# A change to a kernel

A Trainium2 kernel in raw Bass. Each change is traced through the code before it is run; then its result is given, and at the end why.

## The inputs

From the reference program:

~~~python
D_MODEL = 1024
BATCH = 1
SEQ = 256
DEPTH = 1
MEM_TOKENS = 256
EPS = 1e-6
MLA_HEADS = 8
MLA_NOPE = 64
MLA_ROPE = 32
MLA_V = 64
MLA_Q_RANK = 256
MLA_KV_RANK = 128
ROPE_BASE = 10000.0
Q_BLOCK = 128
HY_WIDTH = D_MODEL - MLA_HEADS * MLA_V
HY_ORDER = 2
HY_DIRS = 2
HY_BANDS = 16
HY_EMB = 1 + 2 * HY_BANDS
HY_FFN = 64
HY_TARGET = 1e-2
HY_FAST_PCT = 0.3
HY_SLOW_PCT = 1.5
OFF_Q = 0
OFF_KV = OFF_Q + MLA_Q_RANK
OFF_KR = OFF_KV + MLA_KV_RANK
OFF_HY = OFF_KR + MLA_ROPE
IN_COLS = OFF_HY + 3 * HY_WIDTH
MEM_HEADS = 4
MEM_HEAD_DIM = D_MODEL // MEM_HEADS
N_GROUPS = 4
EXPERTS_PER_GROUP = 8
TOP_K_IN_GROUP = 2
D_EXPERT = 256
D_MIX = D_MODEL
D_LRU = D_MIX // 2
D_ATTN = D_MIX - D_LRU
N_LRU_BLOCKS = 8
LRU_BLOCK = D_LRU // N_LRU_BLOCKS
CONV_WIDTH = 4
LRU_C = 8.0
N_HEADS = 8
HEAD_DIM = D_ATTN // N_HEADS
MOBA_BLOCK = 256
MOBA_TOPK = 3
Q_CHUNK = 32
REL_BUCKETS = 32
REL_MAX_DIST = 128
N_EXPERTS = N_GROUPS * EXPERTS_PER_GROUP
EXPERT_TOPK = 2
MOE_ROWS = 128
N_MOD = 6
def setup_inputs(seed=0):
    out = dict(first_inputs(seed))
    for name, value in second_inputs(seed + 1).items():
        if name != "x":
            out[name + "_2"] = value
    return out
def setup_inputs(seed=0):
    import zlib
    import numpy as np
    out = dict(_drawn_inputs(seed))
    spreads = {}
    factors = {'q_norm_g': 2.975,
     'hy_freq': 5.737,
     'attn_out_g': 3.166,
     'hy_out_g': 2.954,
     'cross_norm_g': 8.0,
     'mem_norm_g': 5.685,
     'ffn_norm_g': 3.702,
     'b_route_group': 7.656,
     'b_route_expert': 4.25,
     'final_norm_g': 20.798,
     'b_ada_2': 3.617,
     'conv_b_2': 8.0,
     'w_gate_a_2': 3.259,
     'b_gate_a_2': 64.0,
     'b_gate_x_2': 23.312,
     'rel_bias_2': 2.814,
     'norm_lru_g_2': 94.589,
     'norm_attn_g_2': 79.118,
     'ln1_b_2': 2.69,
     'b_router_group_2': 38.42,
     'b_router_expert_2': 60.756,
     'ln2_b_2': 2.76}
    for name, (base, spread) in spreads.items():
        noise = np.random.default_rng([zlib.crc32(name.encode()), seed]).standard_normal(out[name].shape)
        drawn = base * np.exp(spread * noise) if base else spread * noise
        out[name] = __import__('jax').numpy.asarray(drawn.astype(out[name].dtype))
    for name, factor in factors.items():
        out[name] = (out[name] * factor).astype(out[name].dtype)
    return out
~~~

## The kernel

This version passes the check below. Parts that the changes do not touch are left out, as marked.

~~~python
import itertools
from contextlib import ExitStack
import concourse.bass as bass
import numpy as np
from concourse import mybir
F32 = mybir.dt.float32
F32R = mybir.dt.float32r
I32 = mybir.dt.int32
ALU = mybir.AluOpType
ACT = mybir.ActivationFunctionType
AXX = mybir.AxisListType.X
P = 128
S = 256
D = 1024
KD = D // P
# ... lines 16 to 24 left out
NE = G * EPG
FE = 256
NPAIR = 2 * S
WIN = {1: 32, 2: 64}
PAD = 64
SORTED = NPAIR + PAD
NX = {b: NPAIR // w for b, w in WIN.items()}
XSTART, XEXPERT, XCOUNT, XRANK = NE, NE + 16, NE + 32, NE + 40
RING = 4
# ... lines 34 to 73 left out
    put("iota", np.tile(np.arange(NPAIR), (P, 1)))
# ... lines 75 to 88 left out
    scale = (NOPE + ROPE) ** -0.5
# ... lines 90 to 201 left out
def two_blocks(nc, A, out):
    ctx = ExitStack()
    with ctx:
# ... lines 205 to 207 left out
        def sem(name):
            if name not in made:
                made[name] = ctx.enter_context(nc.semaphore(name))
            return made[name]
# ... lines 212 to 238 left out
        def T(name, rows=P):
            return tab[0:rows, TAB_AT[name]:TAB_AT[name] + dict(TABS)[name]]
        def C(name, k=0, w=1, rows=P):
            return col[0:rows, COL_AT[name] + k:COL_AT[name] + k + w]
        ident, ones, stack = T("ident"), T("ones"), T("stack")
# ... lines 244 to 285 left out
        gu_sb = area(at, 512)
# ... lines 287 to 296 left out
        y_high, y_low, y_gated = area(at + 1024, 512), area(at + 1536, 512), area(KD * SORTED + NPAIR, 512)
        onto = {1: three(area(at + 2560, 512), 2), 2: three(area(KD * SORTED, 512), 2)}
        listed, listed_x = [area(at + 3072 + 64 * q, 64).rearrange("p (e c) -> p e c", c=2) for q in range(2)]
        hb_x = {b: three(area(at + 3456, 2 * w), 2) for b, w in WIN.items()}
        y_last, y_last_low = area(at + 5632, 512), area(at + 6144, 512)
        turn_x, cur = area(at + 3200, 64), three(area(at + 3296, 4), 2)
# ... lines 303 to 334 left out
        def full(last, stage, j=0):
            last.then_inc(sem(f"bank_full{place(stage, j)[0]}"), 1)
# ... lines 337 to 340 left out
        def free(last, stage, j=0):
# ... lines 342 to 353 left out
        def vacated(sp, i):
# ... lines 355 to 357 left out
            for b, m in enumerate(MOE_AT):
                if m <= prev < m + RUNG[b]:
                    sp.wait_ge(sem(f"down_done{b + 1}"), prev - m + 1 + (RUNG[b] < NE and prev - m >= RING))
# ... lines 361 to 365 left out
        def R(ap):
            return bass.AP(rounded[ap.tensor.name], ap.offset, ap.ap)
# ... lines 368 to 374 left out
        def high(act, name, chunks):
            arrived(act, name)
            for c in chunks:
# ... lines 378 to 385 left out
                nc.scalar.activation(R(h), w, ACT.Copy).then_inc(sem("w_high"), 1)
        def low(dve, name, chunks):
            for c in chunks:
                dve.wait_ge(sem("w_high"), chunks_to(name, c))
                w, h = part_at(name, c)
                nc.vector.tensor_tensor(R(w), w, R(h), ALU.subtract).then_inc(sem("w_low"), 1)
# ... lines 392 to 437 left out
        def _(sp):
# ... lines 439 to 441 left out
            def experts(b):
# ... lines 443 to 448 left out
                first = RING
                if b == 0:
                    first = 3 * RING
# ... lines 452 to 459 left out
                    for e in range(RING + 1, first):
# ... lines 461 to 464 left out
                        sp.wait_ge(sem("down_done1"), last_user + 1)
                        sp.dma_start(ring[:, slot(base + q), GU:SLOT], w[e, :, GU:SLOT]).then_inc(sem(f"slot_down{q}"), 16)
                with sp.Fori(first, NE - RING + 1, RING) as e0:
                    for r in range(RING):
# ... lines 469 to 471 left out
                        sp.wait_ge(sem(f"gu_done{b + 1}"), e0 + (r - RING + 1))
                        sp.dma_start(ring[:, s, 0:GU], src[:, 0:GU]).then_inc(sem(f"slot_full{s}"), 16)
                        sp.wait_ge(sem(f"down_done{b + 1}"), e0 + (r - RING + 1))
# ... lines 475 to 477 left out
                if b == 1:
# ... lines 479 to 482 left out
                    sp.wait_ge(sem("down_done2"), NE - RING + 1)
                    sp.dma_start(ring[:, slot(base), GU:SLOT], src[:, GU:SLOT]).then_inc(sem("slot_down0"), 16)
                n = sp.value_load(tabi[0:1, XCOUNT:XCOUNT + 1], min_val=0, max_val=NX[b + 1] - 1)
                sp.wait_ge(sem(f"down_done{b + 1}"), NE - RING + 2)
# ... lines 487 to 522 left out
        def _(pe):
# ... lines 524 to 602 left out
            def hyena_tok(third):
                for j in range(2):
                    ready(pe, f"hy{third}", j)
                for t in range(TT):
                    ps = take(pe, f"hyT{third}", t)
                    for i in range(4):
                        last = tr(ps[:, i * P:(i + 1) * P], conv_t[:, i, t * P:(t + 1) * P], ident)
# ... lines 610 to 657 left out
            def ada_col(i):
# ... lines 659 to 662 left out
                for a, n in enumerate(parts):
# ... lines 664 to 666 left out
                    if a + 1 < len(parts):
                        mm(ps[:, 256:512], ident, T("iota")[:, 0:256], start=True, stop=True)
# ... lines 669 to 683 left out
            for j, srcs in ((0, (lat[:, :, 0:P], lat[:, :, P:QR])), (1, (lat[:, :, QR:QR + KVR], krb))):
                ps = take(pe, "latT", j)
                for a, src in enumerate(srcs):
                    for t in range(TT):
                        last = tr(ps[:, a * S + t * P:a * S + (t + 1) * P], src[:, t, :], ident)
# ... lines 689 to 725 left out
            def probs_T(stage, src):
                ps = take(pe, stage)
                for kt in range(TT):
                    for t in range(TT):
                        last = tr(ps[:, kt * S + t * P:kt * S + (t + 1) * P], src[:, t, kt * P:(kt + 1) * P], ident)
# ... lines 731 to 765 left out
            for j in range(4):
                ps = take(pe, "mixT", j)
                src, c = (AO, 2 * j) if j < 2 else (Z, 2 * j - 4)
                for a in range(2):
                    for t in range(TT):
                        pe.wait_ge(sem("normed"), upto(NORMS, "ao_n" if j < 2 else "z_n", t))
                        last = tr(ps[:, a * S + t * P:a * S + (t + 1) * P], src[:, t, (c + a) * P:(c + a + 1) * P], ident)
# ... lines 773 to 818 left out
            def moe(b):
# ... lines 820 to 841 left out
                acc = {}
                def start_sum(js):
                    for j in js:
                        acc[j] = take(pe, f"sct{b}", j)
                        mm(acc[j][:, :], ident if b == 1 else alpha, X[:, j // 2, (j % 2) * 512:(j % 2 + 1) * 512],
# ... lines 847 to 857 left out
                mm(ps[:, 0:NE], T("tri"), M12[:, 0, :], start=True, stop=True)
                mm(ps[:, NE:2 * NE], T("tri"), M12[:, 1, :], start=True, stop=False)
# ... lines 860 to 865 left out
                def gather(k, t):
                    for i, x in enumerate((xn_high, xn_low)):
                        last = mm(gx[k][:, :], R(x[:, t, k * P:(k + 1) * P]), R(sel[:, t, :]),
# ... lines 869 to 891 left out
                gu_bank, guT_bank, d_bank, list_bank = expert_banks(b)
                wide, gu_sum, sg, hb, xwin = expert_tiles(b)
# ... lines 894 to 896 left out
                def gate_up(xw, w):
                    if b == 2:
                        for k in range(KD):
                            for g in range(2):
                                o = k % 4 * 512 + g * 256
                                last = mm(gu_bank[g * wide:(g + 1) * wide, 0:256], xw[:, k, :], w[k // 4][:, o:o + 256],
                                          start=k == 0, stop=k == KD - 1)
                        return last
                    for k in range(KD):
                        g = wide * (k % sides)
                        last = mm(gu_bank[g:g + wide, :], xw[:, k, :], w[k // 4][:, k % 4 * 512:(k % 4 + 1) * 512],
                                  start=k < sides, stop=k >= KD - sides)
                    return last
                def gu_T():
                    for c in range(4 if b == 1 else 2):
                        last = tr(guT_bank[:, c * P:(c + 1) * P], gu_sb[:, c * P:(c + 1) * P], ident)
                    return last
                def down(w, hb=hb, d_bank=d_bank):
                    for f in range(2):
                        for half in range(2):
                            o = f * D + half * 512
                            g = 64 * half + 32 * f * (b == 1)
# ... lines 919 to 949 stand in the diff
                    return (r - 1) % RING if b == 1 and not (isinstance(e, int) and e < RING) else r
                def gate_arrived(e, r):
                    if b == 1 and isinstance(e, int) and e == RING:
                        pe.wait_ge(sem("fifth_gu"), 32)
                        return fifth_gu
                    q = rung(e, r)
                    i = base + r - (b == 1 and not (isinstance(e, int) and e < RING))
                    pe.wait_ge(sem(f"slot_full{slot(base + q)}"), (e - r) * (16 // RING) + 16 * (i // RING + 1))
                    return halves(ring[:, slot(base + q), :])
                def down_arrived(e, r):
                    if b == 1 and isinstance(e, int) and e == RING:
                        pe.wait_ge(sem("fifth_down"), 16)
                        return fifth_down
                    q = rung(e, r)
                    ahead = 16 * (NE // RING - (q == RING - 1)) if b == 2 else 0
                    more = 0 if b == 1 and r == 0 and not (isinstance(e, int) and e < RING) else 16
                    pe.wait_ge(sem(f"slot_down{q}"), (e - r) * (16 // RING) + more + ahead)
                    return ring[:, slot(base + q), GU:SLOT]
                def step(e, r, first=()):
                    if 1 not in first:
                        if isinstance(e, int) and e == 1:
                            ready(pe, f"slots{b}")
                        pe.wait_ge(sem(f"gu_sb{b}"), e)
                        gu_T().then_inc(sem(f"guT_done{b}"), 1)
                        if isinstance(e, int) and e == NE:
                            pe.wait_ge(sem("extra_x2"), 1)
                            slot_lists(b, list_bank).then_inc(sem("list2"), 1)
# ... lines 977 to 983 stand in the diff
                        pe.wait_ge(sem(f"xwin{b}"), e)
                    gate_up(xsT[:, :, 0:wide] if first_window else xwin[:, r % 2], gate_arrived(e, r)).then_inc(sem(f"gu_done{b}"), 1)
# ... lines 986 to 1017 stand in the diff
                    with pe.Fori(0, n) as j:
                        w = ring[:, slot(base + b - 1), :]
                        pe.wait_ge(sem(f"extra_x{b}"), j + b)
# ... lines 1021 to 1026 stand in the diff
                            slot_lists(b, gu_bank)
                        gu_T().then_inc(sem(f"extra_gT{b}"), 1)
                        pe.wait_ge(sem(f"extra_h{b}"), j + 1)
# ... lines 1030 to 1043 stand in the diff
            transposed("uT", XN, KD, "xn_u")
            ada(11)
            channel_out("xl", ["win0"], HT, low_x, banks_of("uT"))
            ada_col(10)
            ada_col(11)
# ... lines 1049 to 1133 left out
            for h in range(H1):
                pe.wait_ge(sem("a_norm"), TT * (h + 1))
                ps = take(pe, f"aT{h}")
                for c in range(3):
                    last = tr(ps[:, c * P:(c + 1) * P], prob2[:, h % 2, c * P:(c + 1) * P], ident)
# ... lines 1139 to 1163 left out
        def _(act):
# ... lines 1165 to 1180 left out
            def channel_evac(stage, dst, n, scale, bias=None, even=0):
                for j in range(even, n, 2):
                    ps = got(act, stage, j)
                    for a in range(2):
                        k = 2 * j + a
                        src = ps[:, a * S:(a + 1) * S]
                        if scale is None:
                            last = A_(dst[:, k, :], src, ACT.Copy)
                        elif bias is None:
                            last = A_(dst[:, k, :], src, ACT.Copy, scale=scale(k))
# ... lines 1191 to 1205 left out
            def decays(n, ts):
                for t in ts:
                    for d in range(2):
# ... lines 1209 to 1212 left out
                        A_(env[:, i % 2, :], dec[:, c:c + HW], ACT.Exp, scale=T("negt")[:, t:t + 1]
                           ).then_inc(sem("env"), 1)
            def high_evac(stage, dst, n, scale, bias=None):
                for j in (range(n) if isinstance(n, int) else n):
                    ps = got(act, stage, j)
                    for a in range(2):
                        k = 2 * j + a
                        src = ps[:, a * S:(a + 1) * S]
                        if scale is None:
                            last = A_(R(dst[:, k, :]), src, ACT.Copy)
                        elif bias is None:
                            last = A_(R(dst[:, k, :]), src, ACT.Copy, scale=scale(k))
                        else:
                            last = A_(R(dst[:, k, :]), src, ACT.Identity, scale=scale(k), bias=bias(k))
                    last.then_inc(sem("x_high"), 1)
            def copies(stage, dsts):
                for j, dst in enumerate(dsts):
                    ps = got(act, stage, j)
                    free(A_(dst, ps[:, :], ACT.Copy), stage, j)
            def spectra(n):
                copies(f"sp{n}", [k_c[n][:, 0, :], k_c[n][:, 1, :], k_s[n][:, 0, :], k_s[n][:, 1, :], k_c0[n]])
            def ada_evac(i):
                ps = got(act, f"ada{i}")
                free(A_(ada_sum(i), ps[:, :], ACT.Copy), f"ada{i}")
# ... lines 1237 to 1274 left out
            A_(latTb[:, 0, :], ps[:, 0:S], ACT.Copy, scale=C("q_norm_g", 0))
            free(A_(latTb[:, 1, :], ps[:, S:2 * S], ACT.Copy, scale=C("q_norm_g", 1)), "latT", 0)
            ps = got(act, "latT", 1)
            A_(latTb[:, 2, :], ps[:, 0:S], ACT.Copy, scale=C("kv_norm_g"))
            free(A_(latTb[:, 3, :], ps[:, S:2 * S], ACT.Copy), "latT", 1)
# ... lines 1280 to 1283 left out
            for j in range(4):
                ps = got(act, "uk", j)
                free(A_(KT[0:NOPE, 2 * j:2 * j + 2, :], three(ps[0:NOPE, :], 2), ACT.Copy), "uk", j)
# ... lines 1287 to 1297 left out
            for h in range(H1):
# ... lines 1299 to 1305 left out
                free(A_(probT[:, h % 2, :, :], three(ps[:, :], TT), ACT.Copy), f"pT{h}")
# ... lines 1307 to 1327 left out
            A_(KM[:, 4, :], ps[:, 0:S], ACT.Copy)
            free(A_(KM[:, 5, :], ps[:, S:2 * S], ACT.Copy), "mk", 2)
            for u in range(2):
# ... lines 1331 to 1333 left out
                free(A_(VM[:, 0, u * 512:(u + 1) * 512], ps[:, :], ACT.Copy), "mv", 2 * u)
# ... lines 1335 to 1362 left out
            A_(QX[:, 4, :], ps[:, 0:S], ACT.Copy)
            free(A_(QX[:, 5, :], ps[:, S:2 * S], ACT.Copy), "mq", 2)
            link(A_(idle, eps_2, ACT.Exp))
            def x_out(h):
                ps = got(act, f"xv{h}")
                A_(R(oT[:, 2 * h:2 * h + 2, :]), three(ps[:, :], 2), ACT.Copy).then_inc(sem("x_high"), 1)
            for h in range(XH):
# ... lines 1370 to 1379 left out
                if h >= 1:
# ... lines 1381 to 1383 left out
                    free(A_(probT[:, (h - 1) % 2, :, :], three(ps[:, :], TT), ACT.Copy), f"xT{h - 1}")
            ps = got(act, f"xT{XH - 1}")
            got(act, f"xv{XH - 3}")
            free(A_(probT[:, (XH - 1) % 2, :, :], three(ps[:, :], TT), ACT.Copy), f"xT{XH - 1}")
# ... lines 1388 to 1400 left out
            def moe(b):
# ... lines 1402 to 1405 left out
                if b == 2:
                    A_(alpha, ident, ACT.Copy, scale=ALPHA).then_inc(sem("diag2"), 1)
                channel_evac(f"rT{b}", HT, 4, gain, shift)
                A_(R(xn_high[:, 0, :]), XN[:, 0, :], ACT.Copy).then_inc(sem("xn_high"), 1)
                ps = got(act, f"rt{b}")
                free(A_(turned, ps[:, 0:S], ACT.Copy), f"rt{b}")
                A_(R(xn_high[:, 1, :]), XN[:, 1, :], ACT.Copy).then_inc(sem("xn_high"), 1)
                if b == 2:
                    for k in range(KD):
                        last = A_(diag2[:, k, :], ident, ACT.Copy, scale=mod[:, 40 + k:41 + k])
# ... lines 1416 to 1420 left out
                if b == 2:
                    for j in range(2):
                        ps = got(act, "g2r", j)
                        rows = slice(64 * j, 64 * j + 64)
                        free(A_(g2half[rows, :], ps[rows, :], ACT.Copy), "g2r", j)
                for k in range(0, KD, 2):
                    ps = got(act, f"gx{b}", k)
                    if shift is None:
                        last = A_(xsT[:, k, 0:NPAIR], ps[:, :], ACT.Copy, scale=gain(k))
# ... lines 1430 to 1432 left out
                if b == 1:
                    ps = got(act, "bias")
                    free(A_(brow[0:H1, :], ps[0:H1, :], ACT.Copy), "bias")
                    ready(act, "bias")
                    act.dma_start(bias_rows, brow[0:H1, :]).then_inc(sem("bias_out"), 16)
                gu_bank, guT_bank, d_bank, list_bank = expert_banks(b)
                wide, gu_sum, sg, hb, xwin = expert_tiles(b)
# ... lines 1440 to 1444 left out
                def silu(e):
                    act.wait_ge(sem("gsum1" if b == 1 else "guT_done2"), e + 1)
                    gate_silu().then_inc(sem(f"silu{b}"), 1)
                def evac_gu(e, first=False):
                    act.wait_ge(sem(f"gu_done{b}"), e + 1)
                    if not first:
                        act.wait_ge(sem(f"guT_done{b}"), e)
                    A_(gu_sb[:, 0:gu_cols], gu_bank[:, 0:gu_cols], ACT.Copy).then_inc(sem(f"gu_sb{b}"), 1)
                def weigh(e, i):
                    if b == 1:
                        act.wait_ge(sem("cur1"), e + 1)
                        act.wait_ge(sem("down_done1"), e + 1)
                    else:
                        act.wait_ge(sem("y_gated2"), e + 1)
                    high_part(i).then_inc(sem(f"y_high{b}"), 1)
                def high_part(i):
                    if b == 1:
                        return A_(R(y_high), d_bank[:, :], ACT.Copy, scale=cur[:, i, 1:2])
                    return A_(R(y_high), y_gated, ACT.Copy)
                for e in range(RING):
                    if e >= 1:
                        silu(e - 1)
# ... lines 1467 to 1480 stand in the diff
                    weigh(NE - 1, 1)
                    act.wait_ge(sem("y_gated2"), NE + 1)
                    A_(R(y_last), y_gated, ACT.Copy).then_inc(sem("y_high2"), 1)
                with act.If(n > 0):
                    with act.Fori(0, n) as j:
                        act.wait_ge(sem(f"extra_gu{b}"), j + 1)
                        A_(gu_sb[:, 0:gu_cols], gu_bank[:, 0:gu_cols], ACT.Copy).then_inc(sem(f"extra_gs{b}"), 1)
                        act.wait_ge(sem("extra_sum1" if b == 1 else "extra_gT2"), j + 1)
                        gate_silu().then_inc(sem(f"extra_s{b}"), 1)
                        if b == 1:
                            act.wait_ge(sem("extra_down1"), j + 2)
                        else:
# ... lines 1493 to 1501 stand in the diff
                if j % 2:
                    act.wait_ge(sem("f_gain"), j)
                square(HTf[:, 1536:2048], ps[:, :], ssq_f[:, j:j + 1])
            act.wait_ge(sem("mean"), MEANS.index((0, 0)) + 1)
            link(A_(HTf[:, 0:1024], X[:, 0, :], ACT.Square, bias=mean_z[0, 0], accum_out=ssq_z[0, 0]))
# ... lines 1507 to 1513 left out
            act.wait_ge(sem("bias_out"), 16)
# ... lines 1515 to 1556 left out
            A_(th[:, :, :], th[:, :, :], ACT.Sqrt).then_inc(sem("mult"), 1)
# ... lines 1558 to 1572 left out
            def attention_out(i):
# ... lines 1574 to 1577 left out
                A_(R(aoT[:, i, :]), ps[:, 0:S], ACT.Copy, scale=C("norm_attn_g_2", i)).then_inc(sem("x_high"), 1)
            act.wait_ge(sem("lru_out"), 1)
            for i in range(4):
                A_(R(loT[:, i, :]), hh[:, i, :], ACT.Copy, scale=C("norm_lru_g_2", i)).then_inc(sem("lo_g"), 1)
# ... lines 1582 to 1620 left out
            for u in range(2):
                ps = got(act, "sct2", 2 + u)
                A_(behind[:, u, 0:512], ps[:, :], ACT.Copy, accum_out=z[:, u:u + 1]).then_inc(sem("squares"), 1)
            deviation_of(3, 0)
            act.wait_ge(sem("squares"), squared[0] + 2)
            link(A_(z[:, 2:3], z[:, 0:1], ACT.Copy, scale=-1.0 / D))
            A_(mean_z[3, 1], z[:, 1:2], ACT.Identity, scale=-1.0 / D, bias=z[:, 2:3]).then_inc(sem("mean"), 1)
            act.wait_ge(sem("mean"), MEANS.index((3, 1)) + 1)
            for u in range(2):
                ps = got(act, "sct2", 2 + u)
# ... lines 1631 to 1636 left out
        def _(dve):
# ... lines 1638 to 1645 left out
            def norm_done(tag):
                order.append(tag)
                assert tuple(order) == tuple(n for n, _ in NORMS[:len(order)])
# ... lines 1649 to 1660 left out
            def channel_evac(stage, dst, n, scale, bias=None, even=1):
                for j in range(even, n, 2):
                    ps = got(dve, stage, j)
                    for a in range(2):
                        k = 2 * j + a
                        src = ps[:, a * S:(a + 1) * S]
                        if scale is None:
                            last = V.tensor_copy(dst[:, k, :], src)
                        elif bias is None:
# ... lines 1670 to 1674 left out
            def low_evac(stage, hi, dst, n, scale, bias=None, early=True):
                if not early:
                    got(dve, stage, n - 1)
                for j in (range(n) if isinstance(n, int) else n):
# ... lines 1679 to 1681 left out
                    for a in range(2):
                        k = 2 * j + a
                        src = ps[:, a * S:(a + 1) * S]
                        if scale is None:
                            last = V.tensor_tensor(R(dst[:, k, :]), src, R(hi[:, k, :]), ALU.subtract)
                        elif bias is None:
                            last = V.scalar_tensor_tensor(out=R(dst[:, k, :]), in0=src, scalar=scale(k), in1=R(hi[:, k, :]),
                                                          op0=ALU.mult, op1=ALU.subtract)
                        else:
                            link(V.tensor_scalar(dst[:, k, :], src, scale(k), bias(k), ALU.mult, ALU.add))
                            last = V.tensor_tensor(R(dst[:, k, :]), dst[:, k, :], R(hi[:, k, :]), ALU.subtract)
                    free(last, stage, j)
            def sine_argument(stage, bias, freq):
# ... lines 1695 to 1699 left out
                link(V.tensor_scalar(n, n, MAGIC, None, ALU.subtract))
# ... lines 1701 to 1704 left out
            def lru_scale():
                dve.wait_ge(sem("lam_one"), 1)
                link(V.tensor_scalar(den, one_y, 1.0, None, ALU.subtract))
                link(V.tensor_scalar(is0, den, 0.0, None, ALU.is_equal))
# ... lines 1709 to 1718 left out
            def latents():
# ... lines 1720 to 1724 left out
                kr, kc, ks = lat[:, :, QR + KVR:LAT], three(T("kcos"), TT), three(T("ksin"), TT)
# ... lines 1726 to 1748 left out
            def filter_parts(n, ts):
                for t in ts:
# ... lines 1751 to 1758 left out
                    free(V.scalar_tensor_tensor(out=filt_b, in0=ps[:, :], scalar=T("tmask")[:, t:t + 1],
# ... lines 1760 to 1763 left out
                    V.tensor_tensor(odd[n][:, t, :], filt_f, filt_b, ALU.subtract).then_inc(sem("parts"), 1)
# ... lines 1765 to 1799 left out
            qtab = T("qtab").unsqueeze(1).broadcast_to([P, 2, S])
# ... lines 1801 to 1805 left out
            def spectrum_product(n):
                for f in range(TT):
# ... lines 1808 to 1816 left out
                    V.tensor_tensor(spec_r[:, f, :], spec_r[:, f, :], prod[:, 0, :], ALU.subtract)
# ... lines 1818 to 1903 left out
            def x_out(h):
# ... lines 1905 to 1907 left out
                free(V.tensor_tensor(R(low_m[:, 2 * h:2 * h + 2, :]), three(ps[:, :], 2), R(oT[:, 2 * h:2 * h + 2, :]),
                                     ALU.subtract), f"xv{h}")
# ... lines 1910 to 1925 left out
            def first_hit(hit, values, cand, best, n):
                link(V.tensor_tensor(hit, values, best.unsqueeze(2).broadcast_to([P, TT, n]), ALU.is_equal))
                idx = T("g99" if n == G else "e99").unsqueeze(1).broadcast_to([P, TT, n])
                link(V.tensor_tensor(cand, hit, idx, ALU.mult))
                link(V.tensor_reduce(out=i1g, in_=cand, axis=AXX, op=ALU.min))
                link(V.tensor_tensor(hit, idx, i1g.unsqueeze(2).broadcast_to([P, TT, n]), ALU.is_equal))
            def rank_of_slot(b, slots_):
                w = WIN[b]
                for q in range(4):
                    last = V.tensor_scalar(ranked[b][:, q], slots_.unsqueeze(1).broadcast_to([P, P // w, w]), rank4[:, q:q + 1],
                                           None, ALU.is_equal)
# ... lines 1937 to 1941 left out
            def window(e, i, table=0):
                return dve.value_load(tabi[0:1, bass.ds(table + e, 1)] if not isinstance(e, int)
                                      else tabi[0:1, table + e:table + e + 1], min_val=0, max_val=NPAIR)
            def moe(b):
# ... lines 1946 to 1951 left out
                def split_low(t):
                    dve.wait_ge(sem("xn_high"), TT * (b - 1) + t + 1)
                    V.tensor_tensor(R(xn_low[:, t, :]), XN[:, t, :], R(xn_high[:, t, :]), ALU.subtract
# ... lines 1955 to 1978 left out
                V.tensor_tensor(m2, i2, m1, ALU.subtract).then_inc(sem("logits"), 1)
                V.tensor_tensor(cand4, lgg, gmx.unsqueeze(2).broadcast_to([P, TT, G]), ALU.subtract
# ... lines 1981 to 1988 left out
                link(V.tensor_tensor(starts, incl, counts, ALU.subtract))
# ... lines 1990 to 1995 left out
                iota = T("iota")
                for t in range(TT):
                    link(V.tensor_scalar(R(sel[:, t, :]), iota, pos1[:, t:t + 1], None, ALU.is_equal))
                    V.scalar_tensor_tensor(out=R(sel[:, t, :]), in0=iota, scalar=pos2[:, t:t + 1], in1=R(sel[:, t, :]),
                                           op0=ALU.is_equal, op1=ALU.add).then_inc(sem(f"sel{b}"), 1)
# ... lines 2001 to 2008 left out
                link(V.tensor_tensor(posm, posm, starts.unsqueeze(1).broadcast_to([P, TT, NE]), ALU.subtract))
                link(V.tensor_tensor(prod4, M_both, posm.unsqueeze(1).broadcast_to([P, 2, TT, NE]), ALU.mult))
                link(V.reduce_sum(rank4, prod4.rearrange("p k t e -> p (k t) e"), AXX))
                V.tensor_tensor(pairs[:, :, :, 0].rearrange("p (k t) e -> p k t e", k=2), M_both,
                                T("negt").unsqueeze(1).unsqueeze(3).broadcast_to([P, 2, TT, NE]), ALU.mult)
                V.tensor_tensor(pairs[:, :, :, 1], M_both.rearrange("p k t e -> p (k t) e"),
                                w_both.unsqueeze(2).broadcast_to([P, 4, NE]), ALU.mult)
                def sorted_out(k):
                    ps = got(dve, f"gx{b}", k)
                    if shift is None:
# ... lines 2019 to 2024 left out
                rank_of_slot(b, iota[:, 0:WIN[b]]).then_inc(sem("lists"), 1)
# ... lines 2026 to 2029 left out
                wide, gu_sum, sg, hb, xwin = expert_tiles(b)
# ... lines 2031 to 2044 left out
                def x_window(e, i):
                    s = window(e, i)
                    dve.wait_ge(sem(f"gu_done{b}"), e - 1)
                    V.tensor_copy(xwin[:, i], xsT[:, :, bass.ds(s, wide)]).then_inc(sem(f"xwin{b}"), 1)
                def to_slots(e, i, first=False, lists=listed, column=None):
                    if not first:
                        dve.wait_ge(sem(f"to_tokens{b}"), e - 1)
                    V.tensor_copy(cur[:, i, :], lists[:, bass.ds(e if column is None else column, 1), :].rearrange("p e c -> p (e c)")
                                  ).then_inc(sem(f"cur{b}"), 1)
                    dve.wait_ge(sem(f"cur{b}"), e + 1)
                    V.tensor_scalar(R(onto[b][:, i, :]), iota[:, 0:S], cur[:, i, 0:1], None, ALU.is_equal)
                def gated(i, bank=None):
                    return V.scalar_tensor_tensor(out=y_gated, in0=(d_bank if bank is None else bank)[:, :], scalar=cur[:, i, 1:2], in1=g2half,
                                                  op0=ALU.mult, op1=ALU.mult)
                def y_rest(i):
                    if b == 2:
                        return V.tensor_tensor(R(y_low), y_gated, R(y_high), ALU.subtract)
                    return V.scalar_tensor_tensor(out=R(y_low), in0=d_bank[:, :], scalar=cur[:, i, 1:2], in1=R(y_high),
                                                  op0=ALU.mult, op1=ALU.subtract)
                def low_part(e, i):
                    if b == 2:
                        dve.wait_ge(sem("down_done2"), e + 1)
                        gated(i).then_inc(sem("y_gated2"), 1)
                    dve.wait_ge(sem(f"y_high{b}"), e + 1)
                    y_rest(i).then_inc(sem(f"y_low{b}"), 1)
                gu_bank, guT_bank, d_bank, list_bank = expert_banks(b)
                def gate_sum():
                    return V.reduce_sum(three(gu_sum, 4),
                                        guT_bank[:, :].rearrange("p (c g w) -> p c w g", c=4, g=P // wide), AXX)
                def times_up(to):
# ... lines 2075 to 2088 stand in the diff
                n = NX[b]
                slots = T("iota")[r, 0:n].unsqueeze(2).broadcast_to([1, n, NE])
                def each(v):
                    return v.unsqueeze(1).broadcast_to([1, n, NE])
                def extra_counts():
# ... lines 2094 to 2097 left out
                    link(V.tensor_tensor(xe1, xi1, x1, ALU.subtract))
                def extra_slots():
# ... lines 2100 to 2102 left out
                    link(V.tensor_tensor(tm, slots, each(xe1), ALU.subtract))
# ... lines 2104 to 2114 left out
                def extra_experts():
                    link(V.tensor_tensor(mk, mk, each(T("eid")[r, :]), ALU.mult))
# ... lines 2117 to 2122 left out
                for e in range(2 * RING):
                    if e >= 1:
                        hidden(e - 1, e == 1)
                        x_window(e + 1, (e + 1) % 2)
# ... lines 2127 to 2132 left out
                    elif e == RING + 3:
# ... lines 2134 to 2136 left out
                        if b == 2:
                            rank = dve.value_load(tabi[0:1, XRANK:XRANK + 1], min_val=0, max_val=S)
                            ex = dve.value_load(tabi[0:1, XEXPERT:XEXPERT + 1], min_val=0, max_val=NE - 1)
                            link(V.tensor_copy(turn_x[:, 0:wide], iota[:, bass.ds(rank, wide)]))
                            rank_of_slot(b, turn_x[:, 0:wide]).then_inc(sem("extra_x2"), 1)
                    if e >= 1:
                        to_slots(e - 1, (e - 1) % 2, e < 3)
                        low_part(e - 1, (e - 1) % 2)
                def experts(first, end):
                    with dve.Fori(first, end - RING + 1, RING) as e0:
                        for q in range(RING):
                            hidden(e0 + (q - 1))
# ... lines 2149 to 2159 stand in the diff
                    dve.wait_ge(sem("silu2"), NE + 1)
                    times_up(hb_x[2]).then_inc(sem("hb2"), 1)
                    to_slots(NE, 0, False, listed_x, ex)
                    low_part(NE - 1, 1)
                    dve.wait_ge(sem("y_low2"), NE)
                    dve.wait_ge(sem("down_done2"), NE + 1)
                    gated(0, list_bank).then_inc(sem("y_gated2"), 1)
# ... lines 2167 to 2173 stand in the diff
                        s = dve.value_load(tabi[0:1, bass.ds(XSTART + (b - 1) + j, 1)], min_val=0, max_val=NPAIR)
                        rank = dve.value_load(tabi[0:1, bass.ds(XRANK + (b - 1) + j, 1)], min_val=0, max_val=S - wide)
                        ex = dve.value_load(tabi[0:1, bass.ds(XEXPERT + (b - 1) + j, 1)], min_val=0, max_val=NE - 1)
                        V.tensor_copy(xwin[:, xi], xsT[:, :, bass.ds(s, wide)])
                        V.tensor_copy(turn_x[:, 0:wide], iota[:, bass.ds(rank, wide)]).then_inc(sem(f"cur{b}"), 1)
                        dve.wait_ge(sem(f"cur{b}"), j * 3 + (last_step + 2))
# ... lines 2180 to 2185 left out
                        slots_out(listed_x, list_bank if b == 1 else gu_bank).then_inc(sem(f"cur{b}"), 1)
                        dve.wait_ge(sem(f"cur{b}"), j * 3 + (last_step + 3))
                        V.tensor_copy(cur[:, xi, :], listed_x[:, bass.ds(ex, 1), :].rearrange("p e c -> p (e c)")
                                      ).then_inc(sem(f"cur{b}"), 1)
                        dve.wait_ge(sem(f"cur{b}"), j * 3 + (last_step + 4))
                        dve.wait_ge(sem(f"to_tokens{b}"), j + last_step)
                        V.tensor_scalar(R(onto[b][:, xi, :]), iota[:, 0:S], cur[:, xi, 0:1], None, ALU.is_equal)
                        dve.wait_ge(sem(f"extra_s{b}"), j + 1)
                        times_up(hb_x[b]).then_inc(sem(f"extra_h{b}"), 1)
                        if b == 2:
                            dve.wait_ge(sem("extra_down2"), j + 2)
# ... lines 2197 to 2204 stand in the diff
                if j % 2 == 0:
                    dve.wait_ge(sem("squares"), upto(SQUARES, "f", j))
                cols = slice((j % 2) * 512, (j % 2 + 1) * 512)
                if total is None:
                    last = V.tensor_tensor(X[:, j // 2, cols], ps[:, :], ROW[:, cols], ALU.mult)
# ... lines 2210 to 2224 left out
            dve.wait_ge(sem("rows"), 16)
# ... lines 2226 to 2236 left out
            block2_start(1, mv_[0][:, 1, 0:1], ALU.subtract)
            norm_done("xn_u")
            low(dve, "win0", (0,))
            idb = ident.unsqueeze(1).broadcast_to([P, KD, P])
            for j in range(4):
# ... lines 2242 to 2244 left out
                link(V.tensor_copy(R(HT[:, pair, :]), low_x[:, pair, :]))
                free(V.tensor_tensor(R(low_x[:, pair, :]), low_x[:, pair, :], R(HT[:, pair, :]), ALU.subtract), "uT", j)
# ... lines 2247 to 2287 left out
            dve.wait_ge(sem("mult"), 1)
# ... lines 2289 to 2299 left out
            def backwards(ap):
                step, n = ap.ap[-1]
                return bass.AP(ap.tensor, ap.offset + step * (n - 1), [*ap.ap[:-1], [-step, n]])
# ... lines 2303 to 2318 left out
            def attention_low(i):
# ... lines 2320 to 2322 left out
                free(V.scalar_tensor_tensor(out=R(ao_low[:, i, :]), in0=ps[:, 0:S], scalar=C("norm_attn_g_2", i),
                                            in1=R(aoT[:, i, :]), op0=ALU.mult, op1=ALU.subtract), f"ap{i}")
# ... lines 2325 to 2345 left out
            def gate_weights(u, c):
                arrived(dve, f"wp{u}")
                w, _ = part_at(f"wp{u}", c)
# ... lines 2349 to 2352 left out
            for i in range(4):
                last = V.scalar_tensor_tensor(out=R(lo_low[:, i, :]), in0=hh[:, i, :], scalar=C("norm_lru_g_2", i),
                                              in1=R(loT[:, i, :]), op0=ALU.mult, op1=ALU.subtract)
# ... lines 2356 to 2411 left out
            def mid_norm(t):
                dve.wait_ge(sem("rows"), 48)
# ... lines 2414 to 2432 left out
            dve.wait_ge(sem("rows"), 80)
            def last_norm(t, mean, sub):
                for u in range(2):
                    ps = got(dve, "sct2", 2 * t + u)
# ... lines 2437 to 2445 left out
            for u in range(2):
                ps = got(dve, "sct2", u)
# ... lines 2448 to 2450 left out
            last_norm(0, mv_[3][:, 0, 0:1], ALU.subtract)
# ... lines 2452 to 2455 left out
        def _(pool):
# ... lines 2457 to 2463 left out
            def rooted(tag):
                order.append(tag)
                assert tuple(order) == tuple(n for n, _ in ROOTS[:len(order)])
# ... lines 2467 to 2507 left out
            broadcast_row(ROW[:, 0:1024], "final_norm_g", D, "rows")
# ... lines 2509 to 2527 left out
def _padded(w, rows=P):
# ... lines 2529 to 2598 left out
~~~

## The check

Each version is built for the chip and then run in the instruction-level simulator with its race detector on. The run must end, and the outputs must be finite and agree with the reference within bounds. A version can fail by a data race, a semaphore race, a deadlock, NaN or inf, wrong values, a read of memory that it has not written, or a refusal by the build. The simulator fills memory that was never written with NaN and refuses most reads of bytes that still belong to an earlier tile.

## Change 1, to the kernel above

~~~diff
--- before.py
+++ after.py
@@ -919,31 +919,27 @@
                             last = mm(d_bank[g:g + wide, :], hb[:, f, :], w[:, o:o + 512],
                                       start=b == 1 or f == 0, stop=b == 1 or f == 1)
                     return last
-                def kept_warm(n):
-                    for _ in range(n):
-                        mm(gu_bank[:, 0:256], ident, T("iota")[:, 0:256], start=True, stop=True)
                 def last_to_tokens():
-                    pe.wait_ge(sem("y_high2"), NE + 1)
+                    i = 2 - b
+                    pe.wait_ge(sem(f"y_high{b}"), NE - 1 + b)
                     for t in range(TT):
                         for h in range(2):
                             rows = slice(64 * h, 64 * h + 64)
-                            mm(acc[2 * t + h][:, :], R(onto[2][rows, 0, t * P:(t + 1) * P]), R(y_last[rows, :]),
+                            mm(acc[2 * t + h][:, :], R(onto[b][rows, i, t * P:(t + 1) * P]), R(y_last[rows, :]),
                                start=False, stop=False)
-                    pe.wait_ge(sem("y_low2"), NE + 1)
+                    pe.wait_ge(sem(f"y_low{b}"), NE - 1 + b)
                     for t in range(TT):
                         for h in range(2):
                             rows = slice(64 * h, 64 * h + 64)
-                            full(mm(acc[2 * t + h][:, :], R(onto[2][rows, 0, t * P:(t + 1) * P]), R(y_last_low[rows, :]),
-                                    start=False, stop=True), "sct2", 2 * t + h)
-                def to_tokens(i, end=False):
+                            full(mm(acc[2 * t + h][:, :], R(onto[b][rows, i, t * P:(t + 1) * P]), R(y_last_low[rows, :]),
+                                    start=False, stop=True), f"sct{b}", 2 * t + h)
+                def to_tokens(i):
                     for u in (y_high, y_low):
                         for t in range(TT):
                             for h in range(2):
                                 rows = slice(64 * h, 64 * h + 64)
                                 last = mm(acc[2 * t + h][:, :], R(onto[b][rows, i, t * P:(t + 1) * P]), R(u[rows, :]),
-                                          start=False, stop=end and u is y_low)
-                                if end and u is y_low:
-                                    full(last, f"sct{b}", 2 * t + h)
+                                          start=False, stop=False)
                     return last
                 base = MOE_AT[b - 1]
                 def rung(e, r):
@@ -977,7 +973,7 @@
                         if b == 1 and isinstance(e, int) and e < 3:
                             start_sum((2, 3) if e == 1 else (0, 1))
                         elif b == 1:
-                            for _ in range(1 if isinstance(e, int) else 3):
+                            for _ in range(1 if isinstance(e, int) and e < unrolled else 3):
                                 mm(list_bank[:, 0:256], ident, T("iota")[:, 0:256], start=True, stop=True)
                     first_window = isinstance(e, int) and e == 0
                     if not first_window:
@@ -986,32 +982,29 @@
                     if 0 not in first:
                         pe.wait_ge(sem(f"y_low{b}"), e - 1)
                         to_tokens(r % 2).then_inc(sem(f"to_tokens{b}"), 1)
-                    if isinstance(e, int) and e == NE:
-                        pe.wait_ge(sem("hb2"), NE)
-                        pe.wait_ge(sem("gu_sb2"), NE + 1)
-                        gu_T().then_inc(sem("guT_done2"), 1)
+                    if isinstance(e, int) and e == last_step:
+                        pe.wait_ge(sem(f"hb{b}"), e)
+                        pe.wait_ge(sem(f"gu_sb{b}"), e + 1)
+                        gu_T().then_inc(sem(f"guT_done{b}"), 1)
                     if 1 not in first:
                         pe.wait_ge(sem(f"hb{b}"), e)
                         if b == 1 and isinstance(e, int) and e == 1:
                             ready(pe, "bias")
                         down(down_arrived(e - 1, (r - 1) % RING)).then_inc(sem(f"down_done{b}"), 1)
                 unrolled = 2 * RING if b == 1 else RING
+                last_step = NE - 2 + b
+                looped = NE - RING * (2 - b)
                 for e in range(unrolled):
                     step(e, e % RING, ({0: (0, 1), 1: (0,)}).get(e, ()))
-                with pe.Fori(unrolled, NE - RING + 1, RING) as e0:
+                with pe.Fori(unrolled, looped - RING + 1, RING) as e0:
                     for r in range(RING):
                         step(e0 + r, r)
-                last_step = NE - 2 + b
-                if b == 2:
-                    step(NE, 0)
+                for e in range(looped, last_step + 1):
+                    step(e, e % RING)
                 pe.wait_ge(sem("routed"), b)
                 n = pe.value_load(tabi[0:1, XCOUNT:XCOUNT + 1], min_val=0, max_val=NX[b] - 1)
-                if b == 2:
-                    pe.wait_ge(sem("hb2"), NE + 1)
-                    down(down_arrived(NE, 0), hb_x[2], list_bank).then_inc(sem("down_done2"), 1)
-                else:
-                    pe.wait_ge(sem("gu_sb1"), last_step + 1)
-                    gu_T().then_inc(sem("guT_done1"), 1)
+                pe.wait_ge(sem(f"hb{b}"), last_step + 1)
+                down(down_arrived(last_step, last_step % RING), hb_x[b], list_bank).then_inc(sem(f"down_done{b}"), 1)
                 pe.wait_ge(sem(f"y_low{b}"), last_step)
                 to_tokens(b - 1).then_inc(sem(f"to_tokens{b}"), 1)
                 with pe.If(n > 0):
@@ -1021,6 +1014,7 @@
                         pe.wait_ge(sem(f"extra_w{b}"), j * 16 + 16)
                         gate_up(xwin[:, b - 1], halves(w)).then_inc(sem(f"extra_gu{b}"), 1)
                         if b == 1:
+                            pe.wait_ge(sem("y_low1"), NE)
                             slot_lists(b, list_bank)
                         pe.wait_ge(sem(f"extra_gs{b}"), j + 1)
                         if b == 2:
@@ -1030,14 +1024,7 @@
                         down(w[:, GU:SLOT], hb_x[b]).then_inc(sem(f"extra_down{b}"), 1)
                         pe.wait_ge(sem(f"extra_d{b}"), j * (b + 1) + (b + 1))
                         to_tokens(b - 1).then_inc(sem(f"to_tokens{b}"), 1)
-                if b == 2:
-                    last_to_tokens()
-                else:
-                    pe.wait_ge(sem("hb1"), last_step + 1)
-                    down(down_arrived(last_step, last_step % RING)).then_inc(sem("down_done1"), 1)
-                    kept_warm(4)
-                    pe.wait_ge(sem("y_low1"), last_step + 1)
-                    to_tokens(last_step % 2, True)
+                last_to_tokens()
             moe(1)
             occupy("xl", 0, 4)
             ada(10)
@@ -1467,14 +1454,27 @@
                     evac_gu(e, e == 0)
                     if e >= 1:
                         weigh(e - 1, (e - 1) % 2)
-                with act.Fori(RING, NE - RING + 1, RING) as e0:
+                looped = NE - RING * (2 - b)
+                with act.Fori(RING, looped - RING + 1, RING) as e0:
                     for r in range(RING):
                         silu(e0 + (r - 1))
                         evac_gu(e0 + r)
                         weigh(e0 + (r - 1), (r - 1) % 2)
+                for e in range(looped, NE - 1):
+                    silu(e - 1)
+                    evac_gu(e)
+                    weigh(e - 1, (e - 1) % 2)
+                if b == 1:
+                    silu(NE - 2)
+                    evac_gu(NE - 1)
                 act.wait_ge(sem("routed"), b)
                 n = act.value_load(tabi[0:1, XCOUNT:XCOUNT + 1], min_val=0, max_val=NX[b] - 1)
                 silu(NE - 1)
+                if b == 1:
+                    weigh(NE - 2, 0)
+                    act.wait_ge(sem("cur1"), NE)
+                    act.wait_ge(sem("down_done1"), NE)
+                    A_(R(y_last), list_bank[:, :], ACT.Copy, scale=cur[:, 1, 1:2]).then_inc(sem("y_high1"), 1)
                 if b == 2:
                     evac_gu(NE)
                     silu(NE)
@@ -1493,9 +1493,6 @@
                             act.wait_ge(sem("extra_d2"), j * 3 + 1)
                         high_part(0).then_inc(sem(f"extra_d{b}"), 1)
                 link(A_(idle, eps_2, ACT.Sqrt))
-                if b == 1:
-                    act.wait_ge(sem("to_tokens1"), n + NE - 1)
-                    weigh(NE - 1, (NE - 1) % 2)
             moe(1)
             for j in range(4):
                 ps = got(act, "sct1", j)
@@ -2075,14 +2072,14 @@
                     if b == 1:
                         return V.tensor_tensor(to.rearrange("p a b -> p (a b)"), sg, gu_sum[:, 2 * wide:4 * wide], ALU.mult)
                     return V.tensor_tensor(to, three(sg, 2), up_of(guT_bank), ALU.mult)
-                def hidden(e, first=False):
+                def hidden(e, first=False, to=hb):
                     if b == 1:
                         dve.wait_ge(sem("guT_done1"), e + 1)
                         gate_sum().then_inc(sem("gsum1"), 1)
                     dve.wait_ge(sem(f"silu{b}"), e + 1)
-                    if not first:
+                    if not first and to is hb:
                         dve.wait_ge(sem(f"down_done{b}"), e)
-                    times_up(hb).then_inc(sem(f"hb{b}"), 1)
+                    times_up(to).then_inc(sem(f"hb{b}"), 1)
                 r = slice(0, 1)
                 c1, s1, x1, xi1, xe1 = counts[r, :], starts[r, :], nx[r, :], xincl[r, :], xex[r, :]
                 mk, tm, mb = mk8[b][r], tm8[b][r], mk8b[b][r]
@@ -2149,11 +2146,11 @@
                             x_window(e0 + (q + 1), (q + 1) % 2)
                             to_slots(e0 + (q - 1), (q - 1) % 2)
                             low_part(e0 + (q - 1), (q - 1) % 2)
-                experts(2 * RING, NE)
-                hidden(NE - 1)
+                experts(2 * RING, NE - RING * (2 - b))
                 last_step = NE - 2 + b
                 xi = b - 1
                 if b == 2:
+                    hidden(NE - 1)
                     to_slots(NE - 1, 1)
                     dve.wait_ge(sem("list2"), 1)
                     link(slots_out(listed_x, list_bank))
@@ -2167,7 +2164,20 @@
                     dve.wait_ge(sem("y_high2"), NE + 1)
                     V.tensor_tensor(R(y_last_low), y_gated, R(y_last), ALU.subtract).then_inc(sem("y_low2"), 1)
                 else:
+                    for e in range(NE - RING, NE - 1):
+                        hidden(e - 1)
+                        x_window(e + 1, (e + 1) % 2)
+                        to_slots(e - 1, (e - 1) % 2)
+                        low_part(e - 1, (e - 1) % 2)
+                    hidden(NE - 2)
+                    to_slots(NE - 2, 0)
+                    hidden(NE - 1, to=hb_x[1])
+                    low_part(NE - 2, 0)
                     to_slots(NE - 1, 1)
+                    dve.wait_ge(sem("bias_out"), 16)
+                    dve.wait_ge(sem("y_high1"), NE)
+                    V.scalar_tensor_tensor(out=R(y_last_low), in0=list_bank[:, :], scalar=cur[:, 1, 1:2], in1=R(y_last),
+                                           op0=ALU.mult, op1=ALU.subtract).then_inc(sem("y_low1"), 1)
                 dve.wait_ge(sem(f"gu_done{b}"), last_step + 1)
                 with dve.If(extras > 0):
                     with dve.Fori(0, extras) as j:
@@ -2197,8 +2207,6 @@
                             gated(xi).then_inc(sem("extra_d2"), 1)
                         dve.wait_ge(sem(f"extra_d{b}"), j * (b + 1) + b)
                         y_rest(xi).then_inc(sem(f"extra_d{b}"), 1)
-                if b == 1:
-                    low_part(last_step, last_step % 2)
             moe(1)
             def gained(j, total=None):
                 ps = got(dve, "sct1", j)
~~~

### Trace

1. Hunks in order.
   - PE: `kept_warm` goes. `last_to_tokens` serves both blocks (`onto[b]`, `i = 2 - b`, `y_high{b}`, `y_low{b}`, `sct{b}`). `to_tokens` loses `end`.
   - PE `step`: three dummy matmuls for static `e >= unrolled`. The early `gu_T` moves to `e == last_step`.
   - PE loop: `Fori` ends at `looped`, then static steps run. The last `down` of block 1 uses `hb_x[1]` and `list_bank`.
   - PE extras: new wait `y_low1 >= NE`. The tail becomes `last_to_tokens()`.
   - ACT: loop shortened, static trips, `y_last` written from `list_bank`, old tail `weigh` removed.
   - DVE: `hidden` gains `to`; static trips; `y_last_low` written after `bias_out`; old tail `low_part` removed.

2. Trip ranges, with NE = 32 and RING = 4.
   - Block 1, PE: `looped` = 28, `Fori(8, 25, 4)` covers 8..27, and `range(28, 32)` covers 28..31.
   - Block 2, PE: `looped` = 32, `Fori(4, 29, 4)` covers 4..31, then `step(32, 0)` as before.
   - ACT, block 1: `Fori(4, 25, 4)` covers 4..27, then 28..30, then `silu(30)`, `evac_gu(31)`, `silu(31)`, `weigh(30, 0)` and the `y_last` copy. Block 2 has `range(32, 31)`, which is empty.
   - DVE, block 1: the unrolled part reaches `hidden(6)`. The loop from 8 gives `hidden(7)`..`hidden(26)` and `x_window` up to 28. The static trips give `hidden(27..29)`, `x_window(29..31)` and `to_slots(27..29)`; then come 30 and 31.
   No index is skipped or repeated.

3. Is `last_step` defined when `step` reads it? It is assigned before the first `step` call, so the closure finds it. For block 2 it is 32 = NE, so the early `gu_T` is the same as before. Block 1 never reaches `e == NE`, so the `extra_x2`/`list2` branch stays out.

4. Semaphore totals, block 1.
   - `down_done1`: steps 1..31 give 31, the tail gives 32. ACT waits for 32 before reading `list_bank`.
   - `y_high1`: `weigh(0..30)` gives 31, `y_last` gives 32. `last_to_tokens` waits for NE - 1 + 1 = 32.
   - `y_low1`: 31 from `low_part`, then 32.
   - `cur1`: 32 after `to_slots(31)`. The first extra makes 33, matching `last_step + 2`.
   - `to_tokens1`: steps 2..31 give 30, the tail gives 31; the extras wait for `j + last_step` = 31.
   - `xwin1`: 31, where the old loop also ran `x_window(32)`. The printed PE wait goes no higher than 31, and the extras write `xwin[:, 0]` themselves.

5. Deadlock at the end of block 1?
   PE step 31 runs `gu_T` for 30, `gate_up` for 31 (`gu_done1` 32), `to_tokens` for 29, then waits `hb1 >= 31` and `gu_sb1 >= 32`.
   DVE `hidden(30)` needs `guT_done1` 31, `silu1` 31 and `down_done1` 30. The last comes from PE step 30, and `gu_T` for 30 is already issued. ACT `silu(30)` needs only `gsum1` 31.
   `evac_gu(31)` needs `gu_done1` 32 and `guT_done1` 31, both given. PE then issues `gu_T` for 31 and `down` for 30.
   DVE `hidden(31)` needs `guT_done1` 32 and `silu1` 32. ACT `silu(31)` sits after the `routed` wait, but it sat behind that wait before too and `hidden(31)` depended on it then, so the order relative to `routed` is unchanged.
   Next, `weigh(30)` needs `down_done1` 31 and `cur1` 31; `to_slots(30)` precedes `hidden(31)` on DVE. `low_part(30)` then allows `to_slots(31)`, `cur1` 32 and the `y_last` copy. PE's last `down` needs only `hb1` 32 and its weights. No cycle appears.

6. Is `hidden(31, to=hb_x[1])` safe without the `down_done` wait? It does not touch `hb`, which `down` of 30 may still be reading. `hb_x[1]` has 64 columns at `at + 3456`, the shape used by the extras. An extra rewrites it only after `extra_s1`, which follows `extra_gT1` on PE, behind the last `down`. The Trainium skill's TensorE page says matmuls complete in program order, so the old read is finished.

7. `list_bank` as a down output. `down` uses `g = 64 * half + 32 * f` for block 1, so 0, 32, 64 and 96 are all written over 512 columns with `start=True`. No stale partition reaches ACT or DVE.
   Could the bank coincide with one read at that time? The dummies write it in every step, unguarded beside `guT_bank` and `d_bank` reads, so a bank shared with either would already collide.
   Earlier PE dummies are ordered by the queue. ACT reads after `down_done1` 32; DVE reads after `y_high1` 32, so the two readers do not overlap. That matters because the skill's PSUM page makes even two engines' reads of one bank a collision. In the extras, `pe.wait_ge(sem("y_low1"), NE)` holds `slot_lists`; DVE supplies that count before entering its `If`.

8. Other banks entering the extras. `gate_up` overwrites `gu_bank` after `gu_sb1` 32, hence after the ACT read. `gu_T` overwrites `guT_bank` after `hb1` 32, hence after `gate_sum` of 31. `d_bank` is guarded by `y_low1 >= last_step` = 31.

9. The removed ACT wait `to_tokens1 >= n + NE - 1` protected `y_high` from a late `weigh(31)`. That write now goes to `y_last`. `weigh(30)` writes `y_high` after `down_done1` 31, which follows `to_tokens` for 29 on PE. `low_part(30)` writes `y_low` after `y_high1` 31, so the same chain covers it.

10. Do the kept `onto` and `cur` survive the extras? Block 1 has `xi = 0`, so the extras write `onto[1][:, 0]` and `cur[:, 0]`; expert 31 keeps index 1, which `last_to_tokens` reads with `i = 1`. `to_slots(31)` waits `to_tokens1 >= 30`, which covers `to_tokens(29)`, the last reader of index 1. The order of additions changes only for the last term.

11. Are the operands legal? `scalar_tensor_tensor` takes one PSUM tensor, a [P, 1] scalar and `R(y_last)` in SBUF; block 2 already rounds both `y_last` tiles through `R`. ACT reads PSUM with a pointer scale, as `high_part` does.

12. Who owns the bytes of `y_last` and `y_last_low` in block 1? They lie at `at + 5632` and `at + 6144`, past `hb_x`, which ends at `at + 3584` at most. DVE's `bias_out` wait points to `brow` under `y_last_low`. ACT writes `y_last` without that wait, and its own DMA issue is not completion. The placement of `brow` and of block 1's expert tiles is in left-out lines, so an overlap with `y_last` can be neither shown nor ruled out.

13. Static steps and ring arrivals: with `e = 28..31` ints, `rung` gives (r - 1) % 4 because `e < RING` is false, exactly as the register form did. `down_arrived(31, 3)` uses q = 2 with the same formula. The `e == RING` fifth-expert branch is not met again.

14. Weighing. Counts, order and the freeing of banks all agree on the printed lines. The riskiest new access is `list_bank` holding expert 31 while the extras may reuse it, closed by `pe.wait_ge(sem("y_low1"), NE)`. What remains is the unseen placement of `y_last` in block 1, which would be a race with the bias DMA or a later tile. The forecast is a pass.

Verdict before the run: it passes the check (chance of passing: 80 in 100).

### Result

The version failed with a data race.

~~~text
RaceCondition: Single-core race (core 0)
READ(arena_r) without proper synchronization with prior op WRITE(arena_r) which is DVE instruction #575, but this READ is only synchronized with DVE instructions through #574.
Prior Instruction I-6728 : DVE TensorScalarPtr wait:S[cur1]>=32 out=[dt.float32r@arena_r_set+12032:[[17408, 128], [1, 256]]] in=[dt.float32@tab_set+448:[[1392, 128], [1, 256]], dt.float32@arena_set+12514:[[17408, 128], [1, 1]]] op0=AluOpType.is_equal reverse0=False op1=AluOpType.bypass reverse1=False apply_transpose=False is_tensor_scalar_addr=False is_scalar_tensor_tensor=False is_tensor_tensor_scan=False negate_second_output=False 
Current Instruction I-3020 :  PE Matmult wait:S[y_high1]>=32 out=[dt.float32@bank1_set:[[512, 128], [1, 512]]] in=[dt.float32r@arena_r_set+14848:[[17408, 64], [1, 512]], dt.float32r@arena_r_set+12032:[[17408, 64], [1, 128]]] start_tensor_calc=False stop_tensor_calc=False tile_size=(64, 128) tile_position=(0, 0) 
Prior Instruction Traceback:
  File
~~~

## Trying a fix

The message: PE's Matmult, released by y_high1 >= 32, reads arena_r+12032, which DVE #575 writes; it is ordered only after #574. In `to_slots(NE - 1, 1)` the copy to `cur` raises `cur1` to 32, and the following `V.tensor_scalar` writes `onto[1][:, 1]`, raising nothing. ACT waits for `cur1` 32 and writes `y_last`, so `y_high1` 32 never covers `onto`. The fault comes from sharing `last_to_tokens`: the old `to_tokens` waited for `y_low1`. Block 2 is ordered because DVE raises `y_gated2` after `to_slots`. The repair must put PE's first read behind #575. DVE raises `y_low1` to 32 after that write and after ACT's `y_high1` 32, so block 1 can wait for it without a new semaphore or changed count. The traceback is cut.

~~~diff
--- before.py
+++ after.py
@@ -923,4 +923,6 @@
                     i = 2 - b
                     pe.wait_ge(sem(f"y_high{b}"), NE - 1 + b)
+                    if b == 1:
+                        pe.wait_ge(sem("y_low1"), NE)
                     for t in range(TT):
                         for h in range(2):
~~~

The added wait orders all final block 1 matmuls after DVE's `onto` and `y_last_low` writes. It cannot close a cycle: DVE needs only `bias_out` 16 and `y_high1` 32, and ACT needs the last `down`, issued before this wait. No count moves, and block 2 keeps its order. The unseen placement of `y_last` against later tiles may still hide a second race, which keeps the forecast below certainty. Chance of passing: 84 in 100.

The patched version passed the check.

The run confirms that PE needed order behind the `onto` compare; the patched version was not run on a chip. The patch cures the race but adds order: with `n` = 0, the high matmuls lose their overlap with `y_last_low` and its `bias_out` wait. An increment on the compare, awaited by ACT before `y_last`, would keep it. "DVE needs only `bias_out` 16 and `y_high1` 32" omits `to_tokens1 >= 30` in `to_slots(31)`, which step 31 supplies.

## Why change 1 failed

A read of `onto` has to stand behind a count raised on or after its write; an increment on an earlier DVE instruction does not cover the next one. Before the change, `pe.wait_ge(sem("y_low1"), last_step + 1)` stood ahead of both halves. A chip is exposed too: the Trainium skill's overview says that engines synchronize only through semaphores. A late compare could give PE stale `onto` columns; this was not run on a chip.

The trace in hindsight. Step 10 missed the fault. It closed `onto` with "`to_slots(31)` waits `to_tokens1 >= 30`, which covers `to_tokens(29)`, the last reader of index 1". That settles a write after a read. The opposite direction, what tells PE that the new `onto` has landed, was never asked.

Step 4 had the chain in hand, and its totals are right, but it took "32 after `to_slots(31)`" for the end of the helper without asking which instruction of it raises `cur1`. Step 5 asks who supplies each count, and for `cur1` 31 that answer holds.

The last sentence of step 10 is also wrong, harmlessly: expert 31 was already added after the extras, high part before low part, so no order of additions changes.

Step 7 says that the dummies write `list_bank` "in every step". Steps 0 to 2 of block 1 issue none, since steps 1 and 2 take the `start_sum` branch. Nothing turns on it. Step 14 finds that "order" agrees, which carries the gap of step 10 into the forecast.

Step 12 left the placement of `y_last` open. The patched version keeps that code, and the check raised nothing there.

To carry over. When a consumer's wait is moved from a later semaphore to an earlier one, list every operand it reads and find, for each, the increment that the wait covers, directly or through another engine's wait: the one on its writer or, for a compute writer, on a later compute instruction or drain of the same engine (not on a trailing nop); a count raised midway through a helper says nothing of the helper's last write.
